# A change to a kernel

A Trainium2 kernel in Tile for eight cores. Each change is traced through the code before it is run; then its result is given, and at the end why.

## The inputs

From the reference program:

~~~python
D_MODEL = 2048
BATCH = 1
SEQ = 512
DEPTH = 1
CHUNK = 64
N_META = 16
SSM_WIDTH = D_MODEL // 2
SSM_GROUP = 16
SSM_GROUPS = SSM_WIDTH // SSM_GROUP
SSM_STATE = 64
SB_WIDTH = D_MODEL // 2
SB_HEADS = 8
SB_HEAD_DIM = SB_WIDTH // SB_HEADS
Q_BLOCK = 128
IN_WIDTH = 2 * SSM_WIDTH + 4 * SB_WIDTH
DEEPNORM_ALPHA = (2.0 * DEPTH) ** 0.25
DEEPNORM_BETA = (8.0 * DEPTH) ** -0.25
LN_EPS = 1e-5
DT_MIN = 1e-3
DT_MAX = 1e-1
kernel_name = "hybrid_s5_stickbreaking_gated_deepnorm"
~~~

The reference program's inputs, by name, type and shape, before any split over the cores:

~~~text
x: bfloat16 [1, 512, 2048]
meta_tokens: bfloat16 [16, 2048]
w_in: bfloat16 [1, 2048, 6144]
ssm_lambda_re: bfloat16 [1, 64, 64]
ssm_lambda_im: bfloat16 [1, 64, 64]
ssm_log_dt: bfloat16 [1, 64]
ssm_b_re: bfloat16 [1, 64, 64, 16]
ssm_b_im: bfloat16 [1, 64, 64, 16]
ssm_c_re: bfloat16 [1, 64, 16, 64]
ssm_c_im: bfloat16 [1, 64, 16, 64]
ssm_d: bfloat16 [1, 64, 16]
w_glu: bfloat16 [1, 1024, 2048]
b_glu: bfloat16 [1, 2048]
w_branch_ssm: bfloat16 [1, 1024, 2048]
w_branch_sb: bfloat16 [1, 1024, 2048]
w_gate: bfloat16 [1, 2048, 4096]
b_gate: bfloat16 [1, 4096]
w_out: bfloat16 [1, 2048, 2048]
ln_gain: bfloat16 [1, 2048]
ln_bias: bfloat16 [1, 2048]
~~~

## The kernel

This version passes the check below. Parts that the changes do not touch are left out, as marked.

~~~python
import math
import concourse.bass as bass
from concourse import mybir
BF = mybir.dt.bfloat16
F32 = mybir.dt.float32
AF = mybir.ActivationFunctionType
OP = mybir.AluOpType
ALL = ("core_a", "core_b", "hbm")
ALPHA = 2.0 ** 0.25
EPS = 1e-5
TWO_PI = 2.0 * math.pi
C1 = 6.28125
C2 = 0.0019350051879882812
C3 = TWO_PI - C1 - C2
MAGIC = 12582912.0
PI_SAFE = 3.1415925
NCH = 65
def input_shard_spec():
    return {
        "x": (None, None, ALL),
        "meta_tokens": (None, ALL),
        "ssm_lambda_re": (None, ALL, None),
# ... lines 23 to 35 left out
def kernel(tc, ins, outs):
# ... lines 37 to 40 left out
    V, S, G, PE, SP = nc.vector, nc.scalar, nc.gpsimd, nc.tensor, nc.sync
    groups = [list(range(8))]
    with (
        tc.sbuf_pool(name="wt", bufs=1) as wt,
        tc.sbuf_pool(name="ac", bufs=1) as ac,
        tc.sbuf_pool(name="tm", bufs=2) as tm,
        tc.psum_pool(name="mm", bufs=4) as mm,
        tc.psum_pool(name="aux", bufs=4) as aux,
    ):
        z_all = ac.tile([128, 8, 512], BF, name="z_all")
        s_all = ac.tile([128, 8, 512], BF, name="s_all")
        o_all = ac.tile([128, 8, 512], BF, name="o_all")
        xT = ac.tile([128, 8, 2, 528], BF, name="xT")
        xpiece = [(c, a, b) for c in range(2) for a, b in ((0, 272), (272, 528))]
        shared = [z_all, s_all, o_all]
        cc_guard = tc.collective(replica_groups=groups, shared_outs=[t[:] for t in [*shared, xT]], sems=len(shared) + 4)
        cc = cc_guard.__enter__()
        if True:
            sem_of = {id(t): s for t, s in zip(shared, cc.sems)}
            def allgather(dst, src):
                s = sem_of[id(dst)]
                inc = cc.remote_dma_broadcast_einops(dst[:], src, remote_sem=s, repeat="R p f -> S p R f")
                cc.wait_inc(s, inc, acquire=[dst[:]])
            pid = nc.partition_id()
            ms = tc.manual_schedule(engines={mybir.EngineType.DVE, mybir.EngineType.Pool, mybir.EngineType.PE, mybir.EngineType.Activation, mybir.EngineType.SP})
            ms.__enter__()
            pp_guard = tc.sbuf_pool(name="pp", bufs=1)
            pp = pp_guard.__enter__()
            ident = ac.tile([128, 128], BF, name="ident")
            G.memset(ident[:], 0.0)
            G.affine_select(
                out=ident[:], in_=ident[:], compare_op=OP.not_equal, fill=1.0, base=0, pattern=[[-1, 128]],
                channel_multiplier=1,
            )
            swp = ac.tile([128, 128], BF, name="swp")
            V.tensor_copy(swp[:, 0:64], ident[:, 64:128])
            V.tensor_copy(swp[:, 64:128], ident[:, 0:64])
            sgn = ac.tile([128, 1], F32, name="sgn")
            V.memset(sgn[0:64], 1.0)
            V.memset(sgn[64:128], -1.0)
            zero = ac.tile([128, 528], BF, name="zero")
            V.memset(zero[:], 0.0)
            blk = ac.tile([128, 8, 16], BF, name="blk")
# ... lines 84 to 92 left out
            emask = [ac.tile([128, 1], F32, name=f"emask{e}") for e in range(2)]
# ... lines 94 to 98 left out
            nio = ac.tile([128, NCH], F32, name="nio")
            G.iota(nio[:], pattern=[[1, NCH]], base=0, channel_multiplier=0, allow_small_or_imprecise_dtypes=True)
            xc = ac.tile([128, 4, 256], BF, name="xc")
            mt_sb = ac.tile([16, 256], BF, name="mt_sb")
            w6 = [(pp if i in (0, 2, 3) else wt).tile([128, 16, 128], BF, name=f"w6_{i}") for i in range(6)]
            def load_w6(i, c):
                SP.dma_start(
                    out=w6[i][:].rearrange("p (r c) n -> p r c n", c=2)[:, :, c, :],
                    in_=w_in[0, :, bass.ds(pid * 128 + i * 1024, 128)].rearrange(
                        "(r c p) n -> p r c n", p=128, c=2
                    )[:, :, c, :],
                )
            xv = x[0].rearrange("(t p) d -> p t d", p=128)
            nat = pp.tile([23, 128], BF, name="nat")
            ldt = ac.tile([128, 8], BF, name="ldt")
            bs1 = pp.tile([128, 8, 16], BF, name="bs1")
            bs2 = pp.tile([128, 8, 16], BF, name="bs2")
            cn1 = pp.tile([128, 128], BF, name="cn1")
            cn2 = pp.tile([128, 128], BF, name="cn2")
            br = ins["ssm_b_re"][0].rearrange("g p c -> p g c")
            bi = ins["ssm_b_im"][0].rearrange("g p c -> p g c")
            cr = ins["ssm_c_re"][0].rearrange("g c p -> (g c) p")
            ci = ins["ssm_c_im"][0].rearrange("g c p -> (g c) p")
            for hf in range(2):
                SP.dma_start(out=xc[:, 2 * hf : 2 * hf + 2, :], in_=xv[:, 2 * hf : 2 * hf + 2, :])
            S.dma_start(out=mt_sb[:], in_=ins["meta_tokens"][:, :])
            S.dma_start(out=nat[0:8, 0:64], in_=ins["ssm_lambda_re"][0])
            S.dma_start(out=nat[8:16, 0:64], in_=ins["ssm_lambda_im"][0])
            S.dma_start(out=ldt[:], in_=ins["ssm_log_dt"][0].partition_broadcast(128))
            S.dma_start(out=nat[22:23, :], in_=ins["ssm_d"].rearrange("o g c -> o (g c)"))
            S.dma_start(
                out=nat[16:18, :],
                in_=ins["b_glu"].rearrange("o (i c) -> (o i) c", i=2)[:, bass.ds(pid * 128, 128)],
            )
            for i in range(2):
                S.dma_start(
                    out=nat[18 + 2 * i : 20 + 2 * i, :],
                    in_=ins["b_gate"][0, bass.ds(pid * 256 + i * 2048, 256)].rearrange("(h p) -> h p", p=128),
                )
# ... lines 138 to 147 left out
            load_w6(2, 0)
            load_w6(3, 0)
            for i in (0, 2, 3):
                load_w6(i, 1)
            load_w6(4, 0)
            load_w6(4, 1)
            load_w6(5, 0)
            load_w6(5, 1)
            load_w6(1, 0)
            load_w6(1, 1)
            wg = wt.tile([128, 16, 2, 256], BF, name="wg")
            for i in range(2):
                for hk in range(2):
                    SP.dma_start(
                        out=wg[:, 8 * hk : 8 * hk + 8, i, :],
                        in_=ins["w_gate"][
                            0, hk * 1024 : hk * 1024 + 1024, bass.ds(pid * 256 + i * 2048, 256)
                        ].rearrange("(k p) c -> p k c", p=128),
                    )
            wl = wt.tile([128, 8, 2, 128], BF, name="wl")
# ... lines 168 to 172 left out
            wbb = wt.tile([128, 8, 256], BF, name="wbb")
            SP.dma_start(out=wbb[:], in_=ins["w_branch_sb"][0].rearrange("(k p) c -> p k c", p=128))
            wbs = wt.tile([128, 8, 256], BF, name="wbs")
            SP.dma_start(out=wbs[:], in_=ins["w_branch_ssm"][0].rearrange("(k p) c -> p k c", p=128))
            wo = wt.tile([128, 16, 256], BF, name="wo")
            SP.dma_start(out=wo[:], in_=ins["w_out"][0].rearrange("(k p) c -> p k c", p=128))
            gain = ac.tile([128, 256], BF, name="gain")
            SP.dma_start(out=gain[:], in_=ins["ln_gain"][0].partition_broadcast(128))
            beta = ac.tile([128, 256], BF, name="beta")
            SP.dma_start(out=beta[:], in_=ins["ln_bias"][0].partition_broadcast(128))
            mine = ac.tile([128, 2, 528], BF, name="mine")
            warm = aux.tile([128, 512], F32, name="aux", tag="aux")
            def warm_up(n):
                for _ in range(n):
                    PE.matmul(warm[:], lhsT=zero[:, 0:128], rhs=zero[:, 0:512], start=True, stop=True)
            warm_up(5)
            for i, (c, a, b) in enumerate(xpiece):
                pxt = aux.tile([128, 528], BF, name="aux", tag="aux")
                if a == 0:
                    PE.transpose(pxt[:, 0:16], mt_sb[:, c * 128 : (c + 1) * 128], ident[0:16, 0:16])
                for t in range(2 * (i % 2), 2 * (i % 2) + 2):
                    PE.transpose(
                        pxt[:, 16 + t * 128 : 144 + t * 128], xc[:, t, c * 128 : (c + 1) * 128], ident[:]
                    )
                V.tensor_copy(mine[:, c, a:b], pxt[:, a:b])
            for i, (c, a, b) in enumerate(xpiece):
                s = cc.sems[len(shared) + i]
                inc = cc.remote_dma_broadcast_einops(
                    xT[:, :, c, a:b], mine[:, c, a:b], remote_sem=s, repeat="R p f -> S p R f"
                )
                cc.wait_inc(s, inc, acquire=[xT[:, :, c, a:b]])
            pu = mm.tile([128, 512], F32, name="mm", tag="mm")
            pq = mm.tile([128, 512], F32, name="mm", tag="mm")
            pk = mm.tile([128, 512], F32, name="mm", tag="mm")
            pm = mm.tile([128, 3, 16], F32, name="mm", tag="mm")
            WT = [ac.tile([128, 8, 128], BF, name=f"WT{e}") for e in range(2)]
            CP = ac.tile([128, 8, 8, 32], BF, name="CP")
            V.memset(CP[:], 0.0)
            MT = ac.tile([128, 8, 128], BF, name="MT")
            COS = ac.tile([128, 8, NCH], F32, name="COS")
            SSIN = ac.tile([128, 8, NCH], F32, name="SSIN")
            RD = ac.tile([128, 8, NCH], F32, name="RD")
            W = pp.tile([128, 8, 128], BF, name="W")
            X1b = pp.tile([128, 128], BF, name="X1b")
            CW = pp.tile([128, 8, 128], BF, name="CW")
            par = ac.tile([128, 23], F32, name="par")
            hbias = ac.tile([128, 5], F32, name="hbias")
            def small(name, n=8):
                return ac.tile([128, n], F32, name=name)
            hpi = ac.tile([128, 1], F32, name="hpi")
            V.memset(hpi[:], math.pi / 2)
            def to_nearest(k, v, scale):
                V.tensor_scalar(k, v, scale, MAGIC, OP.mult, OP.add)
                V.tensor_scalar(k, k, -MAGIC, None, OP.add)
            def prep():
                pt = aux.tile([128, 24], BF, name="aux", tag="aux")
                PE.transpose(pt[:, 0:23], nat[:], ident[0:23, 0:23])
                V.tensor_copy(par[:], pt[:, 0:23])
                LR, LI = par[:, 0:8], par[:, 8:16]
                V.tensor_scalar(hbias[:], par[:, 17:22], 0.5, None, OP.mult)
                DT = small("DT")
                S.activation(DT[:], ldt[:], AF.Exp)
                pc = aux.tile([128, 2, 128], BF, name="aux", tag="aux")
                PE.transpose(pc[:, 0, :], cn1[:], ident[:])
                PE.transpose(pc[:, 1, :], cn2[:], ident[:])
                Y1 = pp.tile([128, 8, 16], F32, name="Y1")
                Y2 = pp.tile([128, 8, 16], F32, name="Y2")
                V.tensor_scalar(Y1[:].rearrange("p g c -> p (g c)"), pc[:, 0, :], sgn[:], None, OP.mult)
                V.tensor_scalar(Y2[:].rearrange("p g c -> p (g c)"), pc[:, 1, :], -1.0, None, OP.mult)
# ... lines 242 to 267 left out
                ra = pp.tile([128, 8, NCH], F32, name="ra")
                ka = pp.tile([128, 8, NCH], F32, name="ka")
# ... lines 270 to 284 left out
                PR = ac.tile([128, 9, 8], F32, name="PR")
                PI = ac.tile([128, 9, 8], F32, name="PI")
# ... lines 287 to 302 left out
                ta = ac.tile([128, 4, 8], F32, name="ta")
                tb = ac.tile([128, 4, 8], F32, name="tb")
# ... lines 305 to 314 left out
                X1 = ac.tile([128, 8, 16], F32, name="X1")
                X2 = pp.tile([128, 8, 16], F32, name="X2")
                xt = pp.tile([128, 8, 16], F32, name="xt")
# ... lines 318 to 326 left out
                wa = pp.tile([128, 8, 8, 16], F32, name="wa")
                wb = pp.tile([128, 8, 8, 16], F32, name="wb")
# ... lines 329 to 340 left out
                ca = pp.tile([128, 8, 9, 16], F32, name="ca")
                cb = pp.tile([128, 8, 9, 16], F32, name="cb")
# ... lines 343 to 354 left out
                for e in range(2):
# ... lines 356 to 361 left out
                yield
                S.activation(SSIN[0:64], ra[0:64], AF.Sin, scale=2.0 * PI_SAFE)
                S.activation(SSIN[64:128], ra[64:128], AF.Sin, scale=-2.0 * PI_SAFE)
                S.activation(COS[:], ka[:], AF.Sin, scale=-TWO_PI, bias=hpi[:])
                yield
            steps = prep()
            next(steps)
            warm_up(6)
            for _ in range(4):
                next(steps)
            for i, (c, a, b) in enumerate(xpiece):
                t0 = 256 * (i % 2)
                for p, wi in ((pu, 0), (pq, 2), (pk, 3)):
                    for r in range(8):
                        PE.matmul(
                            p[:, t0 : t0 + 256], lhsT=w6[wi][:, 2 * r + c, :], rhs=xT[:, r, c, 16 + t0 : 272 + t0],
                            start=(i == 0 and r == 0), stop=(i == 3 and r == 7), skip_group_check=True,
                        )
            def meta(i, wi):
                for k in range(16):
                    PE.matmul(
                        pm[:, i, :], lhsT=w6[wi][:, k, :], rhs=xT[:, k // 2, k % 2, 0:16], start=k == 0, stop=k == 15
                    )
            u_sb = ac.tile([128, 528], BF, name="u_sb")
            q_sb = ac.tile([128, 512], BF, name="q_sb")
            k_sb = ac.tile([128, 528], BF, name="k_sb")
            S.activation(u_sb[:, 16:528], pu[:], AF.Copy)
            meta(0, 0)
            S.activation(u_sb[:, 0:16], pm[:, 0, :], AF.Copy)
            meta(1, 3)
            S.activation(q_sb[:], pq[:], AF.Copy)
            S.activation(k_sb[:, 16:528], pk[:], AF.Copy)
            S.activation(k_sb[:, 0:16], pm[:, 1, :], AF.Copy)
            pp_guard.__exit__(None, None, None)
            lp_guard = tc.sbuf_pool(name="lp", bufs=1, reuse_waits="tile")
            lp = lp_guard.__enter__()
            def proj(wslice):
                p = mm.tile([128, 512], F32, name="mm", tag="mm")
                for k in range(16):
                    PE.matmul(p[:], lhsT=wslice(k), rhs=xT[:, k // 2, k % 2, 16:528], start=k == 0, stop=k == 15)
                return p
            meta(2, 4)
            pv = proj(lambda k: w6[4][:, k, :])
            vT = lp.tile([128, 640], BF, name="vT")
            G.memset(vT[:, 528:640], 0.0)
            S.activation(vT[:, 16:528], pv[:], AF.Copy, scale=2.0)
            S.activation(vT[:, 0:16], pm[:, 2, :], AF.Copy, scale=2.0)
            for hf in range(2):
                pw = aux.tile([128, 4, 128], BF, name="aux", tag="aux")
# ... lines 411 to 414 left out
            for hf in range(2):
                pr = aux.tile([128, 4, 128], F32, name="aux", tag="aux")
# ... lines 417 to 424 left out
            V.scalar_tensor_tensor(MT[:, 0, :], ident[:], par[:, 22:23], MT[:, 0, :], OP.mult, OP.add)
            uv = u_sb[:].rearrange("p (n j) -> p n j", j=8)
            Sb = ac.tile([128, 8, NCH], BF, name="Sb")
            g0 = ac.tile([128, 8, NCH], F32, name="g0")
            g1 = ac.tile([128, 8, NCH], F32, name="g1")
            for q in range(4):
                s_ = aux.tile([128, 2, NCH], F32, name="aux", tag="aux")
# ... lines 432 to 439 left out
            py = mm.tile([128, 64, 8], F32, name="mm", tag="mm")
# ... lines 441 to 445 left out
            for hf in range(2):
                sw = aux.tile([128, 4, NCH], F32, name="aux", tag="aux")
# ... lines 448 to 454 left out
            Pt = ac.tile([128, 8, 64], BF, name="Pt")
            Qt = ac.tile([128, 8, 64], BF, name="Qt")
            V.tensor_tensor(Qt[:], g1[:, :, 1:NCH], SSIN[:, :, 1:NCH], OP.mult)
            V.tensor_tensor(Pt[:], g1[:, :, 1:NCH], COS[:, :, 1:NCH], OP.mult)
            tts = []
            att = lp.tile([128, 1344], F32, name="att")
            a0 = 0
            for i in range(4):
                K = 144 + 128 * i
# ... lines 464 to 466 left out
                for c0 in range(0, K, 264):
# ... lines 468 to 470 left out
                    pz = aux.tile([128, 512], F32, name="aux", tag="aux")
# ... lines 472 to 480 left out
            pg = proj(lambda k: w6[5][:, k, :])
            tg2 = lp.tile([128, 512], F32, name="tg2", tag="tga")
            S.activation(tg2[:], pg[:], AF.Tanh, scale=0.5)
            ph = aux.tile([128, 8, 64], F32, name="aux", tag="aux")
            PE.matmul(ph[:], lhsT=swp[:], rhs=Qt[:], start=True, stop=False)
            PE.matmul(ph[:], lhsT=ident[:], rhs=Pt[:], start=False, stop=True)
            Hb = ac.tile([128, 8, 64], BF, name="Hb")
            S.activation(Hb[:], ph[:], AF.Copy)
            v_sb = lp.tile([128, 5, 128], BF, name="v_sb")
            pvt = aux.tile([128, 5, 128], BF, name="aux", tag="aux")
            for b in range(5):
                PE.transpose(pvt[:, b, :], vT[:, b * 128 : (b + 1) * 128], ident[:])
            S.activation(v_sb[:], pvt[:], AF.Copy)
            sgb = lp.tile([128, 512], F32, name="sgb", tag="tgb")
            V.scalar_tensor_tensor(sgb[:], tg2[:], 1.0, pg[:], OP.add, OP.mult)
            pg1 = proj(lambda k: w6[1][:, k, :])
            tg1 = lp.tile([128, 512], F32, name="tg1", tag="tga")
            S.activation(tg1[:], pg1[:], AF.Tanh, scale=0.5)
            for j in range(8):
                for g in range(8):
                    q = g // 2
                    PE.matmul(
                        py[32 * q : 32 * q + 32, :, j], lhsT=CP[:, g, j, :], rhs=Hb[:, g, :], start=False,
                        stop=(g % 2 == 1), skip_group_check=True, tile_position=(0, 32 * q),
                    )
            z_sb = ac.tile([128, 512], BF, name="z_sb")
            S.activation(z_sb[:], py[:].rearrange("p n j -> p (n j)"), AF.Gelu_apprx_tanh)
            allgather(z_all, z_sb[:])
            sgs = lp.tile([128, 512], F32, name="sgs")
            V.scalar_tensor_tensor(sgs[:], tg1[:], 1.0, pg1[:], OP.add, OP.mult)
            gt = [[None, None], [None, None]]
            def gate(i, h):
                p = proj(lambda k: wg[:, k, i, h * 128 : (h + 1) * 128])
                g_ = lp.tile([128, 512], F32, name=f"gt{i}{h}")
                S.activation(g_[:], p[:], AF.Tanh, scale=0.5, bias=hbias[:, 1 + 2 * i + h : 2 + 2 * i + h])
                gt[i][h] = g_
            po = mm.tile([128, 512], F32, name="mm", tag="mm")
            ats = []
            for i in range(4):
                K = 144 + 128 * i
# ... lines 521 to 523 left out
                it = tm.tile([128, 529], F32, name="att_i")
# ... lines 525 to 529 left out
                at = lp.tile([128, nb * 128], BF, name=f"att_a{i}")
# ... lines 531 to 533 left out
            gate(0, 0)
            for i in range(4):
                nb = i + 2
                at = ats[i]
                pat = aux.tile([128, 5, 128], BF, name="aux", tag="aux")
                for b in range(nb):
                    PE.transpose(pat[:, b, :], at[:, b * 128 : (b + 1) * 128], ident[:])
                aT = tm.tile([128, 5, 128], BF, name="att_aT")
                S.activation(aT[:, 0:nb, :], pat[:, 0:nb, :], AF.Copy)
                if i == 1:
                    gate(0, 1)
                for b in range(nb):
                    PE.matmul(
                        po[:, i * 128 : (i + 1) * 128], lhsT=v_sb[:, b, :], rhs=aT[:, b, :], start=b == 0,
                        stop=b == nb - 1,
                    )
            ob = lp.tile([128, 512], BF, name="ob")
            V.tensor_tensor(ob[:], po[:], sgb[:], OP.mult)
            allgather(o_all, ob[:])
            pb = mm.tile([128, 512], F32, name="mm", tag="mm")
            for r in range(8):
                PE.matmul(pb[:], lhsT=wl[:, r, 1, :], rhs=z_all[:, r, :], start=r == 0, stop=r == 7)
            tB = lp.tile([128, 512], F32, name="tB", tag="tga")
            S.activation(tB[:], pb[:], AF.Tanh, scale=0.5, bias=hbias[:, 0:1])
            V.scalar_tensor_tensor(tB[:], tB[:], 1.0, sgs[:], OP.add, OP.mult)
            pa = mm.tile([128, 512], F32, name="mm", tag="mm")
            for r in range(8):
                PE.matmul(pa[:], lhsT=wl[:, r, 0, :], rhs=z_all[:, r, :], start=r == 0, stop=r == 7)
            s_sb = lp.tile([128, 512], BF, name="s_sb")
            V.scalar_tensor_tensor(s_sb[:], pa[:], par[:, 16:17], tB[:], OP.add, OP.mult)
            allgather(s_all, s_sb[:])
            gate(1, 0)
            gate(1, 1)
            m2 = [lp.tile([128, 512], F32, name=f"m2_{h}") for h in range(2)]
            def branch_sb(c0, c1):
                for h in range(2):
                    p = mm.tile([128, 512], F32, name="mm", tag="mm")
                    for r in range(8):
                        PE.matmul(
                            p[:, 0 : c1 - c0], lhsT=wbb[:, r, h * 128 : (h + 1) * 128], rhs=o_all[:, r, c0:c1],
                            start=r == 0, stop=r == 7,
                        )
                    V.scalar_tensor_tensor(
                        m2[h][:, c0:c1], gt[1][h][:, c0:c1], 1.0, p[:, 0 : c1 - c0], OP.add, OP.mult
                    )
            pieces = [(0, 256), (256, 384), (384, 512)]
            mx = [lp.tile([128, 2, c1 - c0], BF, name=f"mx{c0}") for c0, c1 in pieces]
            m_all = [lp.tile([128, 8, 2, c1 - c0], BF, name=f"m_all{c0}") for c0, c1 in pieces]
            st_all = [lp.tile([128, 8, 6], F32, name=f"st_all{i}") for i in range(4)]
            f_all = [lp.tile([128, 8, 256], BF, name=f"f_all{i}") for i in range(4)]
            shared2 = [*m_all, *st_all, *f_all]
            cc_guard.__exit__(None, None, None)
            with tc.collective(replica_groups=groups, shared_outs=[t[:] for t in shared2], sems=len(shared2)) as cc:
                sem_of.update({id(t): s for t, s in zip(shared2, cc.sems)})
                def branch_ssm(i):
                    c0, c1 = pieces[i]
                    n = c1 - c0
                    for h in range(2):
                        p = mm.tile([128, 512], F32, name="mm", tag="mm")
# ... lines 593 to 597 left out
                        t_ = tm.tile([128, 256], F32, name="m1")
# ... lines 599 to 604 left out
                    )
                    cc.wait_inc(s, inc, acquire=[m_all[i][:]])
                branch_sb(0, 256)
                branch_ssm(0)
# ... lines 609 to 611 left out
                epst = lp.tile([128, 1], F32, name="epst")
                V.memset(epst[:], EPS / (ALPHA * ALPHA))
                hh = att[:, 0:1024].rearrange("p (t c) -> p t c", t=4)
                fin = lp.tile([128, 4, 256], BF, name="fin")
                def finish(t):
                    mv = tm.tile([128, 2], F32, name="mv")
                    V.bn_aggr(mv[:], st_all[t][:].rearrange("p r s -> p (r s)"))
                    rs = tm.tile([128, 1], F32, name="rs")
                    S.activation(rs[:], mv[:, 1:2], AF.Sqrt, bias=epst[:])
                    n_ = tm.tile([128, 256], F32, name="nrm")
# ... lines 622 to 628 left out
                for t in range(4):
                    i = next(j for j, (c0, c1) in enumerate(pieces) if c0 <= 128 * t < c1)
                    o0 = 128 * t - pieces[i][0]
                    p = mm.tile([128, 512], F32, name="mm", tag="mm")
# ... lines 633 to 639 left out
                    bst = tm.tile([128, 6], F32, name="bst")
# ... lines 641 to 648 left out
~~~

## The check

Each version is built for the chip and then run in the instruction-level simulator with its race detector on. The run must end, and the outputs must be finite and agree with the reference within bounds. A version can fail by a data race, a semaphore race, a deadlock, NaN or inf, wrong values, a read of memory that it has not written, or a refusal by the build. The simulator fills memory that was never written with NaN and refuses most reads of bytes that still belong to an earlier tile. Tile gives a tile its slot at its first write; tiles of one tag take their slots in the order in which the code first writes them, while other ready work may be reordered; a deadlock over slots is found when the kernel is built.

## Change 1, to the kernel above

~~~diff
--- before.py
+++ after.py
@@ -44,8 +44,9 @@
         tc.sbuf_pool(name="wt", bufs=1) as wt,
         tc.sbuf_pool(name="ac", bufs=1) as ac,
         tc.sbuf_pool(name="tm", bufs=2) as tm,
-        tc.psum_pool(name="mm", bufs=4) as mm,
-        tc.psum_pool(name="aux", bufs=4) as aux,
+        tc.psum_pool(name="mm", bufs=3) as mm,
+        tc.psum_pool(name="aux", bufs=3) as aux,
+        tc.psum_pool(name="px", bufs=1) as px,
     ):
         z_all = ac.tile([128, 8, 512], BF, name="z_all")
         s_all = ac.tile([128, 8, 512], BF, name="s_all")
@@ -66,6 +67,8 @@
             ms.__enter__()
             pp_guard = tc.sbuf_pool(name="pp", bufs=1)
             pp = pp_guard.__enter__()
+            zero = ac.tile([128, 528], BF, name="zero")
+            V.memset(zero[:], 0.0)
             ident = ac.tile([128, 128], BF, name="ident")
             G.memset(ident[:], 0.0)
             G.affine_select(
@@ -78,8 +81,6 @@
             sgn = ac.tile([128, 1], F32, name="sgn")
             V.memset(sgn[0:64], 1.0)
             V.memset(sgn[64:128], -1.0)
-            zero = ac.tile([128, 528], BF, name="zero")
-            V.memset(zero[:], 0.0)
             blk = ac.tile([128, 8, 16], BF, name="blk")
             G.memset(blk[:], 1.0)
             G.affine_select(
@@ -109,7 +110,8 @@
                     )[:, :, c, :],
                 )
             xv = x[0].rearrange("(t p) d -> p t d", p=128)
-            nat = pp.tile([23, 128], BF, name="nat")
+            nat = pp.tile([17, 128], BF, name="nat")
+            natb = pp.tile([6, 128], BF, name="natb")
             ldt = ac.tile([128, 8], BF, name="ldt")
             bs1 = pp.tile([128, 8, 16], BF, name="bs1")
             bs2 = pp.tile([128, 8, 16], BF, name="bs2")
@@ -119,22 +121,21 @@
             bi = ins["ssm_b_im"][0].rearrange("g p c -> p g c")
             cr = ins["ssm_c_re"][0].rearrange("g c p -> (g c) p")
             ci = ins["ssm_c_im"][0].rearrange("g c p -> (g c) p")
-            for hf in range(2):
-                SP.dma_start(out=xc[:, 2 * hf : 2 * hf + 2, :], in_=xv[:, 2 * hf : 2 * hf + 2, :])
+            wg = wt.tile([128, 16, 2, 256], BF, name="wg")
+            def load_wg(i, c):
+                SP.dma_start(
+                    out=wg[:].rearrange("p (r c) i n -> p r c i n", c=2)[:, :, c, i, :],
+                    in_=ins["w_gate"][0, :, bass.ds(pid * 256 + i * 2048, 256)].rearrange(
+                        "(r c p) n -> p r c n", p=128, c=2
+                    )[:, :, c, :],
+                )
+            S.dma_start(out=xc[:, 0:2, :], in_=xv[:, 0:2, :])
             S.dma_start(out=mt_sb[:], in_=ins["meta_tokens"][:, :])
+            S.dma_start(out=xc[:, 2:4, :], in_=xv[:, 2:4, :])
             S.dma_start(out=nat[0:8, 0:64], in_=ins["ssm_lambda_re"][0])
             S.dma_start(out=nat[8:16, 0:64], in_=ins["ssm_lambda_im"][0])
             S.dma_start(out=ldt[:], in_=ins["ssm_log_dt"][0].partition_broadcast(128))
-            S.dma_start(out=nat[22:23, :], in_=ins["ssm_d"].rearrange("o g c -> o (g c)"))
-            S.dma_start(
-                out=nat[16:18, :],
-                in_=ins["b_glu"].rearrange("o (i c) -> (o i) c", i=2)[:, bass.ds(pid * 128, 128)],
-            )
-            for i in range(2):
-                S.dma_start(
-                    out=nat[18 + 2 * i : 20 + 2 * i, :],
-                    in_=ins["b_gate"][0, bass.ds(pid * 256 + i * 2048, 256)].rearrange("(h p) -> h p", p=128),
-                )
+            S.dma_start(out=nat[16:17, :], in_=ins["ssm_d"].rearrange("o g c -> o (g c)"))
             V.tensor_copy(nat[0:16, 64:128], nat[0:16, 0:64])
             load_w6(0, 0)
             SP.dma_start(out=cn1[:, 0:64], in_=cr)
@@ -145,31 +146,29 @@
             SP.dma_start(out=bs1[64:128], in_=bi)
             SP.dma_start(out=bs2[0:64], in_=bi)
             SP.dma_start(out=bs2[64:128], in_=br)
-            load_w6(2, 0)
-            load_w6(3, 0)
-            for i in (0, 2, 3):
+            load_wg(0, 0)
+            load_w6(0, 1)
+            SP.dma_start(
+                out=natb[0:2, :],
+                in_=ins["b_glu"].rearrange("o (i c) -> (o i) c", i=2)[:, bass.ds(pid * 128, 128)],
+            )
+            for i in range(2):
+                SP.dma_start(
+                    out=natb[2 + 2 * i : 4 + 2 * i, :],
+                    in_=ins["b_gate"][0, bass.ds(pid * 256 + i * 2048, 256)].rearrange("(h p) -> h p", p=128),
+                )
+            load_wg(0, 1)
+            for i in (2, 3, 4, 5, 1):
+                load_w6(i, 0)
                 load_w6(i, 1)
-            load_w6(4, 0)
-            load_w6(4, 1)
-            load_w6(5, 0)
-            load_w6(5, 1)
-            load_w6(1, 0)
-            load_w6(1, 1)
-            wg = wt.tile([128, 16, 2, 256], BF, name="wg")
-            for i in range(2):
-                for hk in range(2):
-                    SP.dma_start(
-                        out=wg[:, 8 * hk : 8 * hk + 8, i, :],
-                        in_=ins["w_gate"][
-                            0, hk * 1024 : hk * 1024 + 1024, bass.ds(pid * 256 + i * 2048, 256)
-                        ].rearrange("(k p) c -> p k c", p=128),
-                    )
             wl = wt.tile([128, 8, 2, 128], BF, name="wl")
             for i in range(2):
                 SP.dma_start(
                     out=wl[:, :, i, :],
                     in_=ins["w_glu"][0, :, bass.ds(pid * 128 + i * 1024, 128)].rearrange("(k p) c -> p k c", p=128),
                 )
+            load_wg(1, 0)
+            load_wg(1, 1)
             wbb = wt.tile([128, 8, 256], BF, name="wbb")
             SP.dma_start(out=wbb[:], in_=ins["w_branch_sb"][0].rearrange("(k p) c -> p k c", p=128))
             wbs = wt.tile([128, 8, 256], BF, name="wbs")
@@ -185,26 +184,8 @@
             def warm_up(n):
                 for _ in range(n):
                     PE.matmul(warm[:], lhsT=zero[:, 0:128], rhs=zero[:, 0:512], start=True, stop=True)
-            warm_up(5)
-            for i, (c, a, b) in enumerate(xpiece):
-                pxt = aux.tile([128, 528], BF, name="aux", tag="aux")
-                if a == 0:
-                    PE.transpose(pxt[:, 0:16], mt_sb[:, c * 128 : (c + 1) * 128], ident[0:16, 0:16])
-                for t in range(2 * (i % 2), 2 * (i % 2) + 2):
-                    PE.transpose(
-                        pxt[:, 16 + t * 128 : 144 + t * 128], xc[:, t, c * 128 : (c + 1) * 128], ident[:]
-                    )
-                V.tensor_copy(mine[:, c, a:b], pxt[:, a:b])
-            for i, (c, a, b) in enumerate(xpiece):
-                s = cc.sems[len(shared) + i]
-                inc = cc.remote_dma_broadcast_einops(
-                    xT[:, :, c, a:b], mine[:, c, a:b], remote_sem=s, repeat="R p f -> S p R f"
-                )
-                cc.wait_inc(s, inc, acquire=[xT[:, :, c, a:b]])
             pu = mm.tile([128, 512], F32, name="mm", tag="mm")
-            pq = mm.tile([128, 512], F32, name="mm", tag="mm")
-            pk = mm.tile([128, 512], F32, name="mm", tag="mm")
-            pm = mm.tile([128, 3, 16], F32, name="mm", tag="mm")
+            pm = px.tile([128, 3, 16], F32, name="pm")
             WT = [ac.tile([128, 8, 128], BF, name=f"WT{e}") for e in range(2)]
             CP = ac.tile([128, 8, 8, 32], BF, name="CP")
             V.memset(CP[:], 0.0)
@@ -215,10 +196,13 @@
             W = pp.tile([128, 8, 128], BF, name="W")
             X1b = pp.tile([128, 128], BF, name="X1b")
             CW = pp.tile([128, 8, 128], BF, name="CW")
-            par = ac.tile([128, 23], F32, name="par")
+            par = ac.tile([128, 17], F32, name="par")
+            bia = ac.tile([128, 6], F32, name="bia")
             hbias = ac.tile([128, 5], F32, name="hbias")
             def small(name, n=8):
                 return ac.tile([128, n], F32, name=name)
+            ra = pp.tile([128, 8, NCH], F32, name="ra")
+            ka = pp.tile([128, 8, NCH], F32, name="ka")
             hpi = ac.tile([128, 1], F32, name="hpi")
             V.memset(hpi[:], math.pi / 2)
             def to_nearest(k, v, scale):
@@ -226,19 +210,11 @@
                 V.tensor_scalar(k, k, -MAGIC, None, OP.add)
             def prep():
                 pt = aux.tile([128, 24], BF, name="aux", tag="aux")
-                PE.transpose(pt[:, 0:23], nat[:], ident[0:23, 0:23])
-                V.tensor_copy(par[:], pt[:, 0:23])
+                PE.transpose(pt[:, 0:17], nat[:], ident[0:17, 0:17])
+                V.tensor_copy(par[:], pt[:, 0:17])
                 LR, LI = par[:, 0:8], par[:, 8:16]
-                V.tensor_scalar(hbias[:], par[:, 17:22], 0.5, None, OP.mult)
                 DT = small("DT")
                 S.activation(DT[:], ldt[:], AF.Exp)
-                pc = aux.tile([128, 2, 128], BF, name="aux", tag="aux")
-                PE.transpose(pc[:, 0, :], cn1[:], ident[:])
-                PE.transpose(pc[:, 1, :], cn2[:], ident[:])
-                Y1 = pp.tile([128, 8, 16], F32, name="Y1")
-                Y2 = pp.tile([128, 8, 16], F32, name="Y2")
-                V.tensor_scalar(Y1[:].rearrange("p g c -> p (g c)"), pc[:, 0, :], sgn[:], None, OP.mult)
-                V.tensor_scalar(Y2[:].rearrange("p g c -> p (g c)"), pc[:, 1, :], -1.0, None, OP.mult)
                 yield
                 xl = small("xl")
                 V.tensor_tensor(xl[:], LR, DT[:], OP.mult)
@@ -265,8 +241,6 @@
                 k8 = small("k8")
                 to_nearest(k8[:], rth[:], 8.0 / TWO_PI)
                 V.scalar_tensor_tensor(p8[:], rth[:], 8.0 / TWO_PI, k8[:], OP.mult, OP.subtract)
-                ra = pp.tile([128, 8, NCH], F32, name="ra")
-                ka = pp.tile([128, 8, NCH], F32, name="ka")
                 V.tensor_tensor(
                     ra[:], p8[:].unsqueeze(2).to_broadcast([128, 8, NCH]),
                     nio[:].unsqueeze(1).to_broadcast([128, 8, NCH]), OP.mult,
@@ -338,6 +312,14 @@
                 )
                 V.tensor_copy(RD[:], r8[:].unsqueeze(2).to_broadcast([128, 8, NCH]))
                 V.memset(RD[:, :, 0:1], 0.0)
+                yield
+                pc = aux.tile([128, 2, 128], BF, name="aux", tag="aux")
+                PE.transpose(pc[:, 0, :], cn1[:], ident[:])
+                PE.transpose(pc[:, 1, :], cn2[:], ident[:])
+                Y1 = pp.tile([128, 8, 16], F32, name="Y1")
+                Y2 = pp.tile([128, 8, 16], F32, name="Y2")
+                V.tensor_scalar(Y1[:].rearrange("p g c -> p (g c)"), pc[:, 0, :], sgn[:], None, OP.mult)
+                V.tensor_scalar(Y2[:].rearrange("p g c -> p (g c)"), pc[:, 1, :], -1.0, None, OP.mult)
                 ca = pp.tile([128, 8, 9, 16], F32, name="ca")
                 cb = pp.tile([128, 8, 9, 16], F32, name="cb")
                 sh9 = [128, 8, 9, 16]
@@ -352,6 +334,7 @@
                 V.tensor_tensor(
                     CW[:].rearrange("p g (k c) -> p g k c", c=16), ca[:, :, 0:8, :], cb[:, :, 0:8, :], OP.add
                 )
+                yield
                 for e in range(2):
                     G.tensor_tensor(
                         CP[:].rearrange("p (q e) j m -> p q e j m", e=2)[:, :, e, :, 16 * e : 16 * e + 16],
@@ -359,24 +342,37 @@
                         cb[:].rearrange("p (q e) k c -> p q e k c", e=2)[:, :, e, 1:9, :],
                         OP.add,
                     )
-                yield
-                S.activation(SSIN[0:64], ra[0:64], AF.Sin, scale=2.0 * PI_SAFE)
-                S.activation(SSIN[64:128], ra[64:128], AF.Sin, scale=-2.0 * PI_SAFE)
-                S.activation(COS[:], ka[:], AF.Sin, scale=-TWO_PI, bias=hpi[:])
-                yield
-            steps = prep()
-            next(steps)
-            warm_up(6)
-            for _ in range(4):
-                next(steps)
-            for i, (c, a, b) in enumerate(xpiece):
-                t0 = 256 * (i % 2)
-                for p, wi in ((pu, 0), (pq, 2), (pk, 3)):
-                    for r in range(8):
-                        PE.matmul(
-                            p[:, t0 : t0 + 256], lhsT=w6[wi][:, 2 * r + c, :], rhs=xT[:, r, c, 16 + t0 : 272 + t0],
-                            start=(i == 0 and r == 0), stop=(i == 3 and r == 7), skip_group_check=True,
-                        )
+            def own_piece(i, evac):
+                c, a, b = xpiece[i]
+                pxt = aux.tile([128, 528], BF, name="aux", tag="aux")
+                if a == 0:
+                    PE.transpose(pxt[:, 0:16], mt_sb[:, c * 128 : (c + 1) * 128], ident[0:16, 0:16])
+                for t in range(2 * (i % 2), 2 * (i % 2) + 2):
+                    PE.transpose(
+                        pxt[:, 16 + t * 128 : 144 + t * 128], xc[:, t, c * 128 : (c + 1) * 128], ident[:]
+                    )
+                if evac is V:
+                    V.tensor_copy(mine[:, c, a:b], pxt[:, a:b])
+                else:
+                    S.activation(mine[:, c, a:b], pxt[:, a:b], AF.Copy)
+                s = cc.sems[len(shared) + i]
+                inc = cc.remote_dma_broadcast_einops(
+                    xT[:, :, c, a:b], mine[:, c, a:b], remote_sem=s, repeat="R p f -> S p R f"
+                )
+                cc.wait_inc(s, inc, acquire=[xT[:, :, c, a:b]])
+            def partial(p, wslice, c, h):
+                t0, n = (0, 512) if h is None else (256 * h, 256)
+                for r in range(8):
+                    PE.matmul(
+                        p[:, t0 : t0 + n], lhsT=wslice(2 * r + c), rhs=xT[:, r, c, 16 + t0 : 16 + t0 + n],
+                        start=(c == 0 and not h and r == 0), stop=(c == 1 and h != 0 and r == 7),
+                        skip_group_check=True,
+                    )
+            def proj(wslice):
+                p = mm.tile([128, 512], F32, name="mm", tag="mm")
+                partial(p, wslice, 0, None)
+                partial(p, wslice, 1, None)
+                return p
             def meta(i, wi):
                 for k in range(16):
                     PE.matmul(
@@ -385,27 +381,43 @@
             u_sb = ac.tile([128, 528], BF, name="u_sb")
             q_sb = ac.tile([128, 512], BF, name="q_sb")
             k_sb = ac.tile([128, 528], BF, name="k_sb")
+            gt = [[ac.tile([128, 512], F32, name=f"gt0{h}") for h in range(2)], [None, None]]
+            def wu(k):
+                return w6[0][:, k, :]
+            def wgate(i, h):
+                return lambda k: wg[:, k, i, h * 128 : (h + 1) * 128]
+            warm_up(5)
+            own_piece(0, V)
+            own_piece(1, V)
+            steps = prep()
+            next(steps)
+            warm_up(4)
+            for _ in range(3):
+                next(steps)
+            partial(pu, wu, 0, 0)
+            partial(pu, wu, 0, 1)
+            own_piece(2, S)
+            own_piece(3, S)
+            next(steps)
+            ptb = aux.tile([128, 24], BF, name="aux", tag="aux")
+            PE.transpose(ptb[:, 0:6], natb[:], ident[0:6, 0:6])
+            S.activation(bia[:], ptb[:, 0:6], AF.Copy)
+            S.activation(hbias[:], ptb[:, 1:6], AF.Copy, scale=0.5)
+            S.activation(SSIN[0:64], ra[0:64], AF.Sin, scale=2.0 * PI_SAFE)
+            S.activation(SSIN[64:128], ra[64:128], AF.Sin, scale=-2.0 * PI_SAFE)
+            S.activation(COS[:], ka[:], AF.Sin, scale=-TWO_PI, bias=hpi[:])
+            pg0 = [mm.tile([128, 512], F32, name="mm", tag="mm") for h in range(2)]
+            for h in range(2):
+                partial(pg0[h], wgate(0, h), 0, None)
+            partial(pu, wu, 1, 0)
+            partial(pu, wu, 1, 1)
+            meta(0, 0)
             S.activation(u_sb[:, 16:528], pu[:], AF.Copy)
-            meta(0, 0)
             S.activation(u_sb[:, 0:16], pm[:, 0, :], AF.Copy)
-            meta(1, 3)
-            S.activation(q_sb[:], pq[:], AF.Copy)
-            S.activation(k_sb[:, 16:528], pk[:], AF.Copy)
-            S.activation(k_sb[:, 0:16], pm[:, 1, :], AF.Copy)
-            pp_guard.__exit__(None, None, None)
-            lp_guard = tc.sbuf_pool(name="lp", bufs=1, reuse_waits="tile")
-            lp = lp_guard.__enter__()
-            def proj(wslice):
-                p = mm.tile([128, 512], F32, name="mm", tag="mm")
-                for k in range(16):
-                    PE.matmul(p[:], lhsT=wslice(k), rhs=xT[:, k // 2, k % 2, 16:528], start=k == 0, stop=k == 15)
-                return p
-            meta(2, 4)
-            pv = proj(lambda k: w6[4][:, k, :])
-            vT = lp.tile([128, 640], BF, name="vT")
-            G.memset(vT[:, 528:640], 0.0)
-            S.activation(vT[:, 16:528], pv[:], AF.Copy, scale=2.0)
-            S.activation(vT[:, 0:16], pm[:, 2, :], AF.Copy, scale=2.0)
+            next(steps, None)
+            for h in range(2):
+                partial(pg0[h], wgate(0, h), 1, None)
+                S.activation(gt[0][h][:], pg0[h][:], AF.Tanh, scale=0.5, bias=hbias[:, 1 + h : 2 + h])
             for hf in range(2):
                 pw = aux.tile([128, 4, 128], BF, name="aux", tag="aux")
                 for j in range(4):
@@ -422,7 +434,7 @@
                     blk[:, 4 * hf : 4 * hf + 4, :].unsqueeze(1).to_broadcast([128, 8, 4, 16]),
                     OP.mult,
                 )
-            V.scalar_tensor_tensor(MT[:, 0, :], ident[:], par[:, 22:23], MT[:, 0, :], OP.mult, OP.add)
+            V.scalar_tensor_tensor(MT[:, 0, :], ident[:], par[:, 16:17], MT[:, 0, :], OP.mult, OP.add)
             uv = u_sb[:].rearrange("p (n j) -> p n j", j=8)
             Sb = ac.tile([128, 8, NCH], BF, name="Sb")
             g0 = ac.tile([128, 8, NCH], F32, name="g0")
@@ -437,7 +449,7 @@
                         )
                 S.activation(Sb[:, 2 * q : 2 * q + 2, :], s_[:], AF.Copy)
                 V.tensor_tensor(g0[:, 2 * q : 2 * q + 2, :], s_[:], COS[:, 2 * q : 2 * q + 2, :], OP.mult)
-            py = mm.tile([128, 64, 8], F32, name="mm", tag="mm")
+            py = px.tile([128, 64, 8], F32, name="py", tag="py")
             for d in range(8):
                 PE.matmul(
                     py[:, :, d:8], lhsT=MT[:, d, :], rhs=uv[:, 2:66, 0 : 8 - d], start=d == 0, stop=False,
@@ -456,6 +468,36 @@
             Qt = ac.tile([128, 8, 64], BF, name="Qt")
             V.tensor_tensor(Qt[:], g1[:, :, 1:NCH], SSIN[:, :, 1:NCH], OP.mult)
             V.tensor_tensor(Pt[:], g1[:, :, 1:NCH], COS[:, :, 1:NCH], OP.mult)
+            pq = proj(lambda k: w6[2][:, k, :])
+            S.activation(q_sb[:], pq[:], AF.Copy)
+            ph = aux.tile([128, 8, 64], F32, name="aux", tag="aux")
+            PE.matmul(ph[:], lhsT=swp[:], rhs=Qt[:], start=True, stop=False)
+            PE.matmul(ph[:], lhsT=ident[:], rhs=Pt[:], start=False, stop=True)
+            Hb = ac.tile([128, 8, 64], BF, name="Hb")
+            S.activation(Hb[:], ph[:], AF.Copy)
+            pk = proj(lambda k: w6[3][:, k, :])
+            meta(1, 3)
+            S.activation(k_sb[:, 16:528], pk[:], AF.Copy)
+            S.activation(k_sb[:, 0:16], pm[:, 1, :], AF.Copy)
+            for j in range(8):
+                for g in range(8):
+                    q = g // 2
+                    PE.matmul(
+                        py[32 * q : 32 * q + 32, :, j], lhsT=CP[:, g, j, :], rhs=Hb[:, g, :], start=False,
+                        stop=(g % 2 == 1), skip_group_check=True, tile_position=(0, 32 * q),
+                    )
+            z_sb = ac.tile([128, 512], BF, name="z_sb")
+            S.activation(z_sb[:], py[:].rearrange("p n j -> p (n j)"), AF.Gelu_apprx_tanh)
+            allgather(z_all, z_sb[:])
+            pp_guard.__exit__(None, None, None)
+            lp_guard = tc.sbuf_pool(name="lp", bufs=1, reuse_waits="tile")
+            lp = lp_guard.__enter__()
+            pv = proj(lambda k: w6[4][:, k, :])
+            meta(2, 4)
+            vT = lp.tile([128, 640], BF, name="vT")
+            V.memset(vT[:, 528:640], 0.0)
+            S.activation(vT[:, 16:528], pv[:], AF.Copy, scale=2.0)
+            S.activation(vT[:, 0:16], pm[:, 2, :], AF.Copy, scale=2.0)
             tts = []
             att = lp.tile([128, 1344], F32, name="att")
             a0 = 0
@@ -478,43 +520,6 @@
                     out=tt[:, K - 128 : K], in_=tt[:, K - 128 : K], compare_op=OP.is_gt, fill=-1.0, base=0,
                     pattern=[[-1, 128]], channel_multiplier=1,
                 )
-            pg = proj(lambda k: w6[5][:, k, :])
-            tg2 = lp.tile([128, 512], F32, name="tg2", tag="tga")
-            S.activation(tg2[:], pg[:], AF.Tanh, scale=0.5)
-            ph = aux.tile([128, 8, 64], F32, name="aux", tag="aux")
-            PE.matmul(ph[:], lhsT=swp[:], rhs=Qt[:], start=True, stop=False)
-            PE.matmul(ph[:], lhsT=ident[:], rhs=Pt[:], start=False, stop=True)
-            Hb = ac.tile([128, 8, 64], BF, name="Hb")
-            S.activation(Hb[:], ph[:], AF.Copy)
-            v_sb = lp.tile([128, 5, 128], BF, name="v_sb")
-            pvt = aux.tile([128, 5, 128], BF, name="aux", tag="aux")
-            for b in range(5):
-                PE.transpose(pvt[:, b, :], vT[:, b * 128 : (b + 1) * 128], ident[:])
-            S.activation(v_sb[:], pvt[:], AF.Copy)
-            sgb = lp.tile([128, 512], F32, name="sgb", tag="tgb")
-            V.scalar_tensor_tensor(sgb[:], tg2[:], 1.0, pg[:], OP.add, OP.mult)
-            pg1 = proj(lambda k: w6[1][:, k, :])
-            tg1 = lp.tile([128, 512], F32, name="tg1", tag="tga")
-            S.activation(tg1[:], pg1[:], AF.Tanh, scale=0.5)
-            for j in range(8):
-                for g in range(8):
-                    q = g // 2
-                    PE.matmul(
-                        py[32 * q : 32 * q + 32, :, j], lhsT=CP[:, g, j, :], rhs=Hb[:, g, :], start=False,
-                        stop=(g % 2 == 1), skip_group_check=True, tile_position=(0, 32 * q),
-                    )
-            z_sb = ac.tile([128, 512], BF, name="z_sb")
-            S.activation(z_sb[:], py[:].rearrange("p n j -> p (n j)"), AF.Gelu_apprx_tanh)
-            allgather(z_all, z_sb[:])
-            sgs = lp.tile([128, 512], F32, name="sgs")
-            V.scalar_tensor_tensor(sgs[:], tg1[:], 1.0, pg1[:], OP.add, OP.mult)
-            gt = [[None, None], [None, None]]
-            def gate(i, h):
-                p = proj(lambda k: wg[:, k, i, h * 128 : (h + 1) * 128])
-                g_ = lp.tile([128, 512], F32, name=f"gt{i}{h}")
-                S.activation(g_[:], p[:], AF.Tanh, scale=0.5, bias=hbias[:, 1 + 2 * i + h : 2 + 2 * i + h])
-                gt[i][h] = g_
-            po = mm.tile([128, 512], F32, name="mm", tag="mm")
             ats = []
             for i in range(4):
                 K = 144 + 128 * i
@@ -531,25 +536,26 @@
                 ats.append(at)
                 G.memset(at[:, K : nb * 128], 0.0)
                 V.tensor_tensor(at[:, 0:K], it[:, 1 : K + 1], it[:, 0:K], OP.subtract)
-            gate(0, 0)
-            for i in range(4):
-                nb = i + 2
-                at = ats[i]
-                pat = aux.tile([128, 5, 128], BF, name="aux", tag="aux")
-                for b in range(nb):
-                    PE.transpose(pat[:, b, :], at[:, b * 128 : (b + 1) * 128], ident[:])
-                aT = tm.tile([128, 5, 128], BF, name="att_aT")
-                S.activation(aT[:, 0:nb, :], pat[:, 0:nb, :], AF.Copy)
-                if i == 1:
-                    gate(0, 1)
-                for b in range(nb):
-                    PE.matmul(
-                        po[:, i * 128 : (i + 1) * 128], lhsT=v_sb[:, b, :], rhs=aT[:, b, :], start=b == 0,
-                        stop=b == nb - 1,
-                    )
-            ob = lp.tile([128, 512], BF, name="ob")
-            V.tensor_tensor(ob[:], po[:], sgb[:], OP.mult)
-            allgather(o_all, ob[:])
+            v_sb = lp.tile([128, 5, 128], BF, name="v_sb")
+            pvt = aux.tile([128, 5, 128], BF, name="aux", tag="aux")
+            for b in range(5):
+                PE.transpose(pvt[:, b, :], vT[:, b * 128 : (b + 1) * 128], ident[:])
+            S.activation(v_sb[:], pvt[:], AF.Copy)
+            pg = proj(lambda k: w6[5][:, k, :])
+            tg2 = lp.tile([128, 512], F32, name="tg2", tag="tga")
+            S.activation(tg2[:], pg[:], AF.Tanh, scale=0.5)
+            sgb = lp.tile([128, 512], F32, name="sgb", tag="tgb")
+            V.scalar_tensor_tensor(sgb[:], tg2[:], 1.0, pg[:], OP.add, OP.mult)
+            pg1 = proj(lambda k: w6[1][:, k, :])
+            tg1 = lp.tile([128, 512], F32, name="tg1", tag="tga")
+            S.activation(tg1[:], pg1[:], AF.Tanh, scale=0.5)
+            sgs = lp.tile([128, 512], F32, name="sgs")
+            V.scalar_tensor_tensor(sgs[:], tg1[:], 1.0, pg1[:], OP.add, OP.mult)
+            def gate(i, h):
+                p = proj(wgate(i, h))
+                g_ = lp.tile([128, 512], F32, name=f"gt{i}{h}")
+                S.activation(g_[:], p[:], AF.Tanh, scale=0.5, bias=hbias[:, 1 + 2 * i + h : 2 + 2 * i + h])
+                gt[i][h] = g_
             pb = mm.tile([128, 512], F32, name="mm", tag="mm")
             for r in range(8):
                 PE.matmul(pb[:], lhsT=wl[:, r, 1, :], rhs=z_all[:, r, :], start=r == 0, stop=r == 7)
@@ -560,9 +566,27 @@
             for r in range(8):
                 PE.matmul(pa[:], lhsT=wl[:, r, 0, :], rhs=z_all[:, r, :], start=r == 0, stop=r == 7)
             s_sb = lp.tile([128, 512], BF, name="s_sb")
-            V.scalar_tensor_tensor(s_sb[:], pa[:], par[:, 16:17], tB[:], OP.add, OP.mult)
+            V.scalar_tensor_tensor(s_sb[:], pa[:], bia[:, 0:1], tB[:], OP.add, OP.mult)
             allgather(s_all, s_sb[:])
-            gate(1, 0)
+            po = px.tile([128, 64, 8], F32, name="po", tag="py")[:].rearrange("p n j -> p (n j)")
+            for i in range(4):
+                nb = i + 2
+                at = ats[i]
+                pat = aux.tile([128, 5, 128], BF, name="aux", tag="aux")
+                for b in range(nb):
+                    PE.transpose(pat[:, b, :], at[:, b * 128 : (b + 1) * 128], ident[:])
+                aT = tm.tile([128, 5, 128], BF, name="att_aT")
+                S.activation(aT[:, 0:nb, :], pat[:, 0:nb, :], AF.Copy)
+                if i == 1:
+                    gate(1, 0)
+                for b in range(nb):
+                    PE.matmul(
+                        po[:, i * 128 : (i + 1) * 128], lhsT=v_sb[:, b, :], rhs=aT[:, b, :], start=b == 0,
+                        stop=b == nb - 1,
+                    )
+            ob = lp.tile([128, 512], BF, name="ob")
+            V.tensor_tensor(ob[:], po, sgb[:], OP.mult)
+            allgather(o_all, ob[:])
             gate(1, 1)
             m2 = [lp.tile([128, 512], F32, name=f"m2_{h}") for h in range(2)]
             def branch_sb(c0, c1):
~~~

### Trace

1. The diff, in order.
- Pools: `mm` and `aux` go from 4 to 3 buffers; `px` with `bufs=1` is new.
- `zero` and its memset move up.
- `nat` shrinks to 17 rows; `natb` (6 rows) is new; the bias loads move to SP and `xc` to the S queue.
- `wg` loads go through `load_wg`; weight loads are reordered.
- The transposes and four broadcasts become `own_piece`; `pm` moves to `px`.
- `par` has 17 columns; `bia` is new; `ra`, `ka` move out of `prep`; the `Y1`/`Y2` block moves down; yields and the Sin calls move.
- `partial` and a new `proj` appear; `gt[0]` moves to `ac` and is computed early.
- `py` and `po` share tag `py` in `px`; q, k, z, v and the attention output are reordered; `pp` closes after the z gather.

2. PSUM space. `mm` takes 3 banks and `aux` 3. `px` has two tags, `pm` (3*16*4 = 192 B) and `py` (64*8*4 = 2048 B), one bank each. The sum is 8, the bank count the Trainium skill's PSUM page states. The largest `aux` tile is 2048 B (`pr`, `ph`), so every tile fits a bank.

3. Does `warm` jam `aux` with three slots? First writes run `warm`, `pxt` 0, `pxt` 1, `pt`. `warm` is written again by `warm_up(4)`, after `pt`. Strict rotation would put `pt` on `warm`'s slot and stop PE. Slots come from a free pool, however, and `pxt` 0 is freed by V's `tensor_copy(mine...)`, which waits for nothing later on PE. So `pt` gets that slot. After `warm_up(4)` the third slot is free too. Later `pw`, `pr`, `s_`, `sw` and `pz` are made one at a time, each with its readers beside it as far as printed.

4. `mm` slots. First writes: `pu`, `pg0[0]`, `pg0[1]` fill three. `pq` is fourth and needs `pu`, released by `S.activation(u_sb[:, 16:528], pu[:]...)`. That copy needs `partial(pu, wu, 1, 1)`, issued on PE before `pq`. `pk` then takes a `pg0` slot after its Tanh. Further on, `pg`, `pg1`, `pb` fill three and `pa` needs `pg`, whose last reader is V's `sgb`, printed before. No cycle.

5. Accumulation flags of `partial`. For `pu`: (c=0,h=0) gives start at r=0; (0,1) has `not h` False, so no start; (1,0) has neither; (1,1) stops at r=7. The skill's PSUM page says `first_mm` clears bits over the whole bank, so columns 256..511 find clear bits at their first matmul and overwrite, then add. For h=None: start at c=0,r=0, stop at c=1,r=7, 16 matmuls on columns 0..511. `pg0[0]` and `pg0[1]` are open together with `pu`, but each has its own bank. Each result is a full sum.

6. Does `wg` still hold the same rows? Row (r c p) is (2r+c)*128+p and lands at k = 2r+c, the old k*128+p mapping. `wslice(2*r+c)` meets `xT[:, r, c, ...]`: r=0,c=0 gives k=0; r=3,c=1 gives 7; r=7,c=1 gives 15. Matched.

7. Biases. `natb` rows 0..1 are b_glu, 2..3 and 4..5 b_gate, all 128 columns written. `ptb[:, 1:6]*0.5` gives hbias 0 = b_glu row 1 and 1+2i+h = b_gate, as before. `bia[:, 0:1]` is b_glu row 0, replacing the old `par[:, 16:17]`. `nat[16:17]` is ssm_d, and MT now reads `par[:, 16:17]`. The read `ptb[:, 1:6]` starts 2 bytes into PSUM in bf16; the PSUM page allows such reads at a multiple of the element size. `pt[:, 0:17]` is an odd count, so the half-word at column 17 becomes zero; nothing printed reads it.

8. Does the generator run far enough? Before, five `next` calls reached the closing yield without StopIteration, and the Sin calls had run, so there were five yields: one after `Y2`, two in left-out lines, one before the Sin calls, one at the end. Now the last two are gone and two are added, after `RD` and after `CW`: five again. Calls are 1+3+1, reaching yield five, then `next(steps, None)`, which runs the CP loop to the end. `CW` is ready before `pr`, `ra` and `ka` before the Sin calls, and `CP` is written before the `py` matmuls that read it. Whether `Y1` is read in 242 to 340 is left out; its printed neighbours there build X and W, while `ca`, `cb` follow the new place.

9. Could the gathers deadlock? PE runs `partial(pu, wu, 0, ...)`, waiting for pieces 0 and 1 from all cores, before the transposes of pieces 2 and 3. Every core sends pieces 0 and 1 earlier, with no wait on pieces 2 or 3. Each piece keeps its own semaphore, indices 3 to 6 of seven; z, s, o keep 0, 1, 2. The s gather now precedes o; neither semaphore is shared, so no wait can be met by another's increments. `mine` slices are disjoint, so S copying piece 2 does not touch a source still being sent.

10. `px` lifetimes. `py` is first written in the d loop, last read by the Gelu into `z_sb`. `po` is first written in the attention loop, well after on PE, and its slot wait needs only that S read. `meta(1, 3)` and `meta(2, 4)` restart `pm`'s bank: bits clear, data stays, and other columns are complete. Against S reads in that bank, Tile's bank tracking orders the two. `po` is an AP of [128, 512]; the merge of n and j is contiguous, and V takes only one PSUM input with `sgb` in SBUF.

11. Pool close. `w6[0]`, `w6[2]`, `w6[3]`, `W`, `CW`, `ra`, `ca` and `natb` live in `pp`. Their last printed uses, `pq`, `pk`, `meta(1, 3)` and the CP loop, all precede `pp_guard.__exit__`. `lp` waits per tile through `reuse_waits="tile"`. No `lp` tile is created earlier: `gt[0]` is now in `ac`.

12. SBUF. `ac` gains two 2048 B gates and 24 B of `bia`, and loses 24 B of `par`. `lp` loses the same 4096 B. `pp` gains 256 B for `natb`. Printed sizes put `pp` near 41 KiB and `lp` near 68 KiB, so `lp` sets the peak, and the sum grows by padding at most. A full total cannot be formed from the printed lines.

13. Remaining reads. `hbias` is written by S before the Tanh of `pg0`; `q_sb` and `k_sb` (0:16 and 16:528) are full before attention; `vT[:, 528:640]` is memset by V before the transposes; `gt[0]` is set before `branch_ssm`. The DMAs moved to the S queue are plain copies, legal there.

14. Weighing. No fault was found on printed lines. The riskiest new access is `pt` taking an `aux` slot while `warm` still has `warm_up(4)` to come; it is closed by V's copy out of `pxt` 0, which frees a different slot. Residual risk lies in the left-out `prep` lines and exact space. The forecast is that the version passes.

Verdict before the run: it passes the check (chance of passing: 84 in 100).

### Result

The version passed the check.

## Why change 1 passed

A near version failed with a data race:

~~~text
concourse.bass_interp.WorkerRaceCondition: Worker process crashed during simulation: 1 (exit code 1), 2 (exit code 1), 4 (exit code 1), 5 (exit code 1), 6 (exit code 1), 7 (exit code 1), 8 (exit code 1)
Worker 1 raised bass_rust.RaceCondition: Multi-core race on xT_115: prior op issued by core 2, current op issued by core 2 (detected on core 0)
WRITE(xT_115) without proper synchronization with prior op WRITE(xT_115) that updates collective_3_88 to 6, but this WRITE only waited on collective_3_88 >= 0.
[cut]
~~~

From that version to this one:

~~~diff
--- before.py
+++ after.py
@@ -185,20 +185,4 @@
                 for _ in range(n):
                     PE.matmul(warm[:], lhsT=zero[:, 0:128], rhs=zero[:, 0:512], start=True, stop=True)
-            warm_up(5)
-            for i, (c, a, b) in enumerate(xpiece):
-                pxt = aux.tile([128, 528], BF, name="aux", tag="aux")
-                if a == 0:
-                    PE.transpose(pxt[:, 0:16], mt_sb[:, c * 128 : (c + 1) * 128], ident[0:16, 0:16])
-                for t in range(2 * (i % 2), 2 * (i % 2) + 2):
-                    PE.transpose(
-                        pxt[:, 16 + t * 128 : 144 + t * 128], xc[:, t, c * 128 : (c + 1) * 128], ident[:]
-                    )
-                V.tensor_copy(mine[:, c, a:b], pxt[:, a:b])
-            for i, (c, a, b) in enumerate(xpiece):
-                s = cc.sems[len(shared) + i]
-                inc = cc.remote_dma_broadcast_einops(
-                    xT[:, :, c, a:b], mine[:, c, a:b], remote_sem=s, repeat="R p f -> S p R f"
-                )
-                cc.wait_inc(s, inc, acquire=[xT[:, :, c, a:b]])
             pu = mm.tile([128, 512], F32, name="mm", tag="mm")
             pm = px.tile([128, 3, 16], F32, name="pm")
~~~

The easiest place to break was the move of the x broadcasts into `own_piece`. A copy left behind would push every piece of `xT` twice, because the moved function contains the same `cc.remote_dma_broadcast_einops(xT[:, :, c, a:b], mine[:, c, a:b], ...)`. This version deletes the old loops, so `own_piece(0, V)` to `own_piece(3, S)` send each piece once: eight senders add 2 each, 16 on that piece's own semaphore.

The near version differs only in keeping `warm_up(5)`, the transposes and the four broadcasts ahead of `own_piece`. Each piece then goes out twice into the same bytes on the same `cc.sems[len(shared) + i]`. The message fits: two writes of `xT_115`, both issued by core 2 and detected on core 0, the prior one raising `collective_3_88` to 6 and the current one having waited only for >= 0. It does not name the piece; the pair is likely the old loop's push and the `own_piece` push of one piece.

The rule comes from the settled facts and the message. `cc.wait_inc` executes nothing by default and holds later work of this core, such as its accesses of `acquire=`, so the first push's count on core 0 does not hold core 2's second push. The kernel before the change was protected by having only the first loop. Neither version was run on a chip.

The trace in hindsight. The forecast was right. Step 9 came nearest to deciding it: one semaphore per piece, indices 3 to 6 of seven, and no send waiting on pieces 2 or 3. It never states that each piece is now pushed only once, which is what the near version's failure turns on; step 1 only records that the broadcasts "become `own_piece`". Step 12 gives `lp` its size before the change: the printed `lp` tiles now sum to about 64 KiB, and to 68 KiB only with the two gates that moved to `ac`; `lp` is still larger than `pp`, so the step's conclusion stands. The yield count in step 8 leans on left-out `prep` lines, and the `lp` sum in step 12 on partly printed tiles. The pass settles the open doubts about `pt` taking a freed `aux` slot, about SBUF space, and about where `Y1` is first read.

To carry over. When a remote broadcast moves into a helper, count the pushes per destination slice and semaphore over the whole kernel and confirm that the old block is gone: `cc.wait_inc` on the receiver does not by itself hold another core's second push into the same bytes.
